# HGRN value projections produced in token-major layout, with the input-projection order, group timing and scratch slots rearranged around them

A Trainium2 kernel in Tile, reviewed for correctness before it was run.

## The reference

~~~python
import jax, jax.numpy as jnp
from jax import lax
import numpy as np
D_MODEL = 2048
BATCH = 1
SEQ = 256
DEPTH = 1
HG_HEADS = 8
HG_KDIM = 128
HG_VDIM = 128
HG_QF = HG_HEADS * HG_KDIM
HG_WIDTH = HG_HEADS * HG_VDIM
HG_CHUNK = 64
AT_HEADS = 16
AT_KV_HEADS = 2
AT_HEAD_DIM = 64
AT_GROUP = AT_HEADS // AT_KV_HEADS
AT_WIDTH = AT_HEADS * AT_HEAD_DIM
AT_KV_WIDTH = AT_KV_HEADS * AT_HEAD_DIM
WINDOW = 128
BLOCK = 128
D_FF = 4 * D_MODEL
EPS = 1e-6
SPLIT_SIZES = (HG_QF, HG_QF, HG_WIDTH, HG_WIDTH, AT_WIDTH, AT_KV_WIDTH, AT_KV_WIDTH, D_MODEL, D_MODEL)
D_IN = sum(SPLIT_SIZES)
kernel_name = "hybrid_hgrn2_swa_sink_gated"
def rmsnorm(x, g):
    xf = x.astype(jnp.float32)
    y = xf * lax.rsqrt(jnp.mean(xf * xf, axis=-1, keepdims=True) + EPS)
    return (y * g.astype(jnp.float32)).astype(x.dtype)
def alibi_slopes(n):
    return jnp.asarray(2.0 ** (-8.0 * (np.arange(n, dtype=np.float32) + 1.0) / n), dtype=jnp.float32)
def hgrn2(q, f_logit, i, lb):
    bsz, t_len, _ = q.shape
    n_chunks = t_len // HG_CHUNK
    c = HG_CHUNK
    lb = lb.astype(jnp.float32)
    qf = jax.nn.silu(q.astype(jnp.float32))
    fg = lb + (1.0 - lb) * jax.nn.sigmoid(f_logit.astype(jnp.float32))
    kf = 1.0 - fg
    logf = jnp.log(fg)
    def chunks(a, d):
        return a.reshape(bsz, n_chunks, c, HG_HEADS, d).transpose(0, 1, 3, 2, 4)
    q_c = chunks(qf, HG_KDIM)
    k_c = chunks(kf, HG_KDIM)
    g_c = chunks(logf, HG_KDIM)
    v_c = chunks(i.astype(jnp.float32), HG_VDIM)
    cum = jnp.cumsum(g_c, axis=3)
    ref = cum[:, :, :, c // 2 - 1:c // 2]
    a = jnp.einsum('bnhck,bnhsk->bnhcs', q_c * jnp.exp(cum - ref), k_c * jnp.exp(ref - cum))
    causal = jnp.tril(jnp.ones((c, c), dtype=bool))
    a = jnp.where(causal, a, 0.0)
    o_intra = jnp.einsum('bnhcs,bnhsv->bnhcv', a, v_c)
    last = cum[:, :, :, -1:]
    q_out = q_c * jnp.exp(cum)
    k_state = k_c * jnp.exp(last - cum)
    decay_last = jnp.exp(last[:, :, :, 0, :])
    def step(state, xs):
        qo, ks, vs, dl = xs
        o = jnp.einsum('bhck,bhkv->bhcv', qo, state)
        state = dl[..., None] * state + jnp.einsum('bhck,bhcv->bhkv', ks, vs)
        return state, o
    xs = (jnp.moveaxis(q_out, 1, 0), jnp.moveaxis(k_state, 1, 0),
          jnp.moveaxis(v_c, 1, 0), jnp.moveaxis(decay_last, 1, 0))
    s0 = jnp.zeros((bsz, HG_HEADS, HG_KDIM, HG_VDIM), jnp.float32)
    _, o_inter = lax.scan(step, s0, xs)
    o = o_intra + jnp.moveaxis(o_inter, 0, 1)
    return o.transpose(0, 1, 3, 2, 4).reshape(bsz, t_len, HG_HEADS, HG_VDIM)
def swa_sinks(q, k, v, sinks):
    bsz, t_len = q.shape[0], q.shape[1]
    nb = t_len // BLOCK
    qb = q.reshape(bsz, nb, BLOCK, AT_KV_HEADS, AT_GROUP, AT_HEAD_DIM)
    pad = jnp.zeros((bsz, BLOCK, AT_KV_HEADS, AT_HEAD_DIM), k.dtype)
    def band(a):
        ap = jnp.concatenate([pad, a], axis=1).reshape(bsz, nb + 1, BLOCK, AT_KV_HEADS, AT_HEAD_DIM)
        return jnp.concatenate([ap[:, :-1], ap[:, 1:]], axis=2)
    kb = band(k)
    vb = band(v)
    scale = AT_HEAD_DIM ** -0.5
    s = jnp.einsum('bnqhgd,bnkhd->bnhgqk', qb, kb).astype(jnp.float32) * scale
    qi = jnp.arange(BLOCK)[:, None]
    kj = jnp.arange(2 * BLOCK)[None, :]
    dist = qi + BLOCK - kj
    in_band = (dist >= 0) & (dist < WINDOW)
    blk = jnp.arange(nb)[:, None, None]
    valid = in_band[None] & ((blk > 0) | (kj[None] >= BLOCK))
    slopes = alibi_slopes(AT_HEADS)
    bias = -slopes[:, None, None] * dist.astype(jnp.float32)[None]
    s = s + bias.reshape(AT_KV_HEADS, AT_GROUP, BLOCK, 2 * BLOCK)[None, None]
    s = jnp.where(valid[None, :, None, None], s, -jnp.inf)
    sink = sinks.astype(jnp.float32).reshape(AT_KV_HEADS, AT_GROUP)[None, None, :, :, None, None]
    m = jnp.maximum(jnp.max(s, axis=-1, keepdims=True), sink)
    p = jnp.exp(s - m)
    p = p / (jnp.sum(p, axis=-1, keepdims=True) + jnp.exp(sink - m))
    o = jnp.einsum('bnhgqk,bnkhd->bnqhgd', p.astype(v.dtype), vb)
    return o.reshape(bsz, t_len, AT_WIDTH)
def setup_inputs(seed: int = 0) -> dict:
    key = jax.random.key(seed)
    ks = jax.random.split(key, 14)
    f32 = jnp.float32
    L = DEPTH
    return {
        "x": jax.random.normal(ks[0], (BATCH, SEQ, D_MODEL), f32),
        "norm_mix": 1.0 + 0.1 * jax.random.normal(ks[1], (L, D_MODEL), f32),
        "w_in": jax.random.normal(ks[2], (L, D_MODEL, D_IN), f32) * D_MODEL ** -0.5,
        "lb_logits": 0.5 * jax.random.normal(ks[3], (L, HG_QF), f32),
        "hg_norm": 1.0 + 0.1 * jax.random.normal(ks[4], (L, HG_VDIM), f32),
        "q_norm": 1.0 + 0.1 * jax.random.normal(ks[5], (L, AT_HEAD_DIM), f32),
        "k_norm": 1.0 + 0.1 * jax.random.normal(ks[6], (L, AT_HEAD_DIM), f32),
        "sinks": 0.5 * jax.random.normal(ks[7], (L, AT_HEADS), f32),
        "w_hg_out": jax.random.normal(ks[8], (L, HG_WIDTH, D_MODEL), f32) * HG_WIDTH ** -0.5,
        "w_at_out": jax.random.normal(ks[9], (L, AT_WIDTH, D_MODEL), f32) * AT_WIDTH ** -0.5,
        "w_out": jax.random.normal(ks[10], (L, D_MODEL, D_MODEL), f32) * D_MODEL ** -0.5,
        "norm_ffn": 1.0 + 0.1 * jax.random.normal(ks[11], (L, D_MODEL), f32),
        "w_up": jax.random.normal(ks[12], (L, D_MODEL, D_FF), f32) * D_MODEL ** -0.5,
        "w_down": jax.random.normal(ks[13], (L, D_FF, D_MODEL), f32) * (0.5 * D_FF ** -0.5),
    }
def reference(x, norm_mix, w_in, lb_logits, hg_norm, q_norm, k_norm, sinks,
              w_hg_out, w_at_out, w_out, norm_ffn, w_up, w_down):
    bsz, t_len, _ = x.shape
    lbp = jax.nn.softmax(lb_logits.astype(jnp.float32), axis=0)
    lower_bounds = jnp.cumsum(lbp, axis=0) - lbp[0:1]
    offsets = [int(v) for v in np.cumsum(SPLIT_SIZES)[:-1]]
    for l in range(DEPTH):
        h = rmsnorm(x, norm_mix[l])
        z = h @ w_in[l]
        hq, hf, hi, hgate, aq, ak, av, g_hg, g_at = jnp.split(z, offsets, axis=-1)
        o_hg = hgrn2(hq, hf, hi, lower_bounds[l]).astype(x.dtype)
        o_hg = rmsnorm(o_hg, hg_norm[l]) * jax.nn.silu(hgate.reshape(bsz, t_len, HG_HEADS, HG_VDIM))
        y_hg = o_hg.reshape(bsz, t_len, HG_WIDTH) @ w_hg_out[l]
        qa = rmsnorm(aq.reshape(bsz, t_len, AT_HEADS, AT_HEAD_DIM), q_norm[l])
        ka = rmsnorm(ak.reshape(bsz, t_len, AT_KV_HEADS, AT_HEAD_DIM), k_norm[l])
        va = av.reshape(bsz, t_len, AT_KV_HEADS, AT_HEAD_DIM)
        y_at = swa_sinks(qa, ka, va, sinks[l]) @ w_at_out[l]
        mixed = jax.nn.sigmoid(g_hg) * y_hg + jax.nn.sigmoid(g_at) * y_at
        x = x + mixed @ w_out[l]
        h2 = rmsnorm(x, norm_ffn[l])
        x = x + jnp.square(jax.nn.relu(h2 @ w_up[l])) @ w_down[l]
    return x
_drawn_inputs = setup_inputs
def setup_inputs(seed=0):
    import zlib
    import numpy as np
    out = dict(_drawn_inputs(seed))
    spreads = {}
    factors = {'q_norm': 3.847, 'k_norm': 3.766, 'sinks': 36.931}
    for name, (base, spread) in spreads.items():
        noise = np.random.default_rng([zlib.crc32(name.encode()), seed]).standard_normal(out[name].shape)
        drawn = base * np.exp(spread * noise) if base else spread * noise
        out[name] = __import__('jax').numpy.asarray(drawn.astype(out[name].dtype))
    for name, factor in factors.items():
        out[name] = (out[name] * factor).astype(out[name].dtype)
    return out
~~~

## The kernel before

This version passed the check below.

Parts that the change does not touch are left out, as marked.

~~~python
import math
from contextlib import ExitStack
import numpy as np
import concourse.bass as bass
import concourse.tile as tile
from concourse import mybir
from concourse._compat import with_exitstack
F32 = mybir.dt.float32
F32R = mybir.dt.float32r
I32 = mybir.dt.int32
AF = mybir.ActivationFunctionType
ALU = mybir.AluOpType
AX = mybir.AxisListType
PSUM = bass.MemoryType.PSUM
P = 128
T = 256
D = 2048
KT = D // P
EPS = 1e-6
HG_HEADS = 8
AT_HEADS = 16
CHUNK = 64
D_FF = 8192
LN2 = math.log(2.0)
N_IN = 74
N_UP = D_FF // P
N_DOWN = D_FF // P
C_ID, C_DIST, C_MASK = 0, 128, 512
R_ONES, R_BLK = 0, 128
C_W = 640
R_W = 256
P_NM, P_NF, P_LB, P_HGN, P_QN, P_KN, P_SINK = 0, 16, 32, 40, 41, 42, 43
P_W = 59
# ... lines 34 to 48 left out
):
    nc = tc.nc
    ctx.enter_context(tc.manual_schedule())
    big = ctx.enter_context(tc.tile_pool(name="big", bufs=1))
    big.tile([P, 224], F32, name="pad0")
    raws = ctx.enter_context(tc.tile_pool(name="raws", bufs=4))
    split = ctx.enter_context(tc.tile_pool(name="split", bufs=3))
    ev = ctx.enter_context(tc.tile_pool(name="ev", bufs=2))
    base = ctx.enter_context(tc.tile_pool(name="base", bufs=1))
    psm = ctx.enter_context(tc.tile_pool(name="psm", bufs=4, space=PSUM))
    pss = ctx.enter_context(tc.tile_pool(name="pss", bufs=4, space=PSUM))
# ... lines 60 to 68 left out
    S_MIX = N_IN
    S_OUT = S_MIX + KT
    S_FF = S_OUT + KT
    S_END = len(chunks)
    AHEAD = 3
    N_START = 4
    T_START = 12
    START_LEAD = 4
    dg = base.tile([P, 2, 2, P], F32R, name="dg")
    cr = base.tile([P, R_W], F32R, name="cr")
    rstd = base.tile([P, T], F32, name="rstd")
    consts = base.tile([P, C_W], F32, name="consts")
    params = base.tile([P, 64], F32, name="params")[:, 0:P_W]
    lb = base.tile([P, HG_HEADS], F32, name="lb")
    omlb = base.tile([P, HG_HEADS], F32, name="omlb")
    kn8 = base.tile([P, 8], F32, name="kn8")[:, 0:1]
    r1 = base.tile([P, 8], F32, name="r1")[:, 0:2]
    sm = base.tile([P, 4, 2], F32, name="sm")
    base.tile([P, 24], F32, name="pad")
# ... lines 88 to 96 left out
    def load(i):
        if i < S_END:
            raw_of[i] = raws.tile([P, KT, P], F32, tag="raw", name=f"raw{i}")
            nc.sync.dma_start(raw_of[i], chunks[i])
    def split_hi(h):
        i, q = divmod(h, 2)
        if N_START <= i < S_END:
            hi = hi_of[h] = split.tile([P, 8, P], F32R, tag="hi", bufs=4, name=f"hi{h}")
            nc.scalar.copy(hi, raw_of[i][:, 8 * q : 8 * q + 8, :])
    def split_lo(h):
        i, q = divmod(h, 2)
        if N_START <= i < S_END:
            lo = lo_of[h] = split.tile([P, 8, P], F32R, tag="lo", bufs=3, name=f"lo{h}")
            nc.vector.tensor_sub(lo, raw_of[i][:, 8 * q : 8 * q + 8, :], hi_of[h].bitcast(F32))
    def split_act(dst, src, copy=nc.scalar.copy):
        copy(dst[..., 0, :], src)
        nc.vector.tensor_sub(dst[..., 1, :], src, dst[..., 0, :].bitcast(F32))
# ... lines 114 to 140 left out
    def psum_main(i):
        return psm.tile([P, 2 * T], F32, tag="mm", name=f"mm{i}")
    def psum_side(n):
        return pss.tile([P, 512], F32, tag="sd", name=n)
    def total(ps, n):
        t = ev.tile([P, T], F32, tag="t", name=f"t{n}")
        s = ev.tile([P, T], F32, tag="s", bufs=3, name=f"s{n}")
# ... lines 148 to 164 left out
    def open_pool(name, bufs):
        st = ExitStack()
        pools[name] = (st, st.enter_context(tc.tile_pool(name=name, bufs=bufs)))
# ... lines 168 to 170 left out
    pe_side, post = {}, {}
    def at_pe(s, f):
        pe_side.setdefault(s, []).append(f)
    def at_post(s, f):
        post.setdefault(s, []).append(f)
    acts = {}
    def new_act(key, tag):
        acts[key] = big.tile([P, KT, 2, T], F32R, tag=tag, name=key)
        return acts[key]
    hT = new_act("hT", "A")
    xs = big.tile([P, KT, 2, T], F32, tag="C", name="xs")
# ... lines 182 to 186 left out
    aqz = ap_pool.tile([P, 8, T], F32, name="aqz")
    akz = ap_pool.tile([P, T], F32, name="akz")
    avz = ap_pool.tile([P, T], F32, name="avz")
    avt = ap_pool.tile([P, 2, P], F32, name="avt")
    start = open_pool("start", 6)
    cr0 = aqz[:, 0, :]
    raw0 = [start.tile([P, KT, P], F32, bufs=1, name=f"raw{i}") for i in range(N_START)]
# ... lines 194 to 222 left out
    def start_split(n):
# ... lines 224 to 229 left out
        hi = start.tile([P, 4, P], F32R, tag="shi", name=f"shi{n}")
        lo = start.tile([P, 4, P], F32R, tag="slo", name=f"slo{n}")
# ... lines 232 to 251 left out
    def sums(ps, lhsT, hi, lo):
        nc.tensor.matmul(ps, lhsT=lhsT, rhs=hi, start=True, stop=False)
        nc.tensor.matmul(ps, lhsT=lhsT, rhs=lo, start=False, stop=True)
    def norm_tok(total_sq, r):
        v, q = sm[:, 1, :], sm[:, 2, :]
# ... lines 257 to 263 left out
        for t in range(2):
            nc.scalar.activation(dg[:, 0, t, :], ident, AF.Copy, scale=r[:, t : t + 1])
            nc.vector.scalar_tensor_tensor(
                dg[:, 1, t, :], ident, r[:, t : t + 1], dg[:, 0, t, :].bitcast(F32), ALU.mult, ALU.subtract
            )
    norm_ps = {}
    def norm_pe(name):
        ps = norm_ps[name] = psum_side(f"rstd{name}")
        sums(ps[:, 0:T], ones, *(dg[:, a].rearrange("p t c -> p (t c)") for a in range(2)))
    def norm_post(name):
        nc.scalar.copy(rstd, norm_ps[name][:, 0:T])
    def squares(t):
        part = xtok[:, 8 * t : 8 * t + 8, :]
        nc.scalar.activation(part, part, AF.Square, accum_out=sm[:, 0, t : t + 1])
    at_post(7, lambda: squares(0))
    at_post(8, lambda: squares(1))
    at_post(8, lower_bounds)
    at_post(9, constants)
    at_post(9, lambda: norm_tok(sm[:, 0, :], r1))
    at_pe(10, lambda: norm_pe("1"))
    at_post(11, lambda: norm_post("1"))
    evac = {}
    def evac_z(ps, n, dst):
        s = total(ps, n)
        nc.gpsimd.tensor_mul(dst, s, rstd)
    hg = {}
    def to_hgrn():
        close_pool("start")
        hg["pool"] = hp = open_pool("hg", 1)
        hg["aT"] = [hp.tile([P, 4, P], F32, name=f"aT{i}") for i in range(2)]
        for t in hg["aT"]:
            nc.gpsimd.memset(t, 0.0)
    def group(g):
        b = 8 * g
        H = (2 * g, 2 * g + 1)
        st = {}
        def g2(n):
            return hg["pool"].tile([P, 2, T], F32, tag="g2", bufs=9, name=f"{n}_{g}")
        def g2r(n):
            return hg["pool"].tile([P, 4, P], F32R, tag="g2", bufs=9, name=f"{n}_{g}")
        def zt():
            if "z" not in st:
                st["z"] = hg["pool"].tile([P, 6, T], F32, tag="z", bufs=2, name=f"z_{g}")
            return st["z"]
        def vt():
            if "vT" not in st:
                st["vT"] = hg["pool"].tile([P, 2, T], F32, tag="vT", name=f"vT_{g}")
            return st["vT"]
        for j in range(6):
            evac[b + j] = [(1, 0, lambda ps, n, j=j: evac_z(ps, n, zt()[:, j, :]))]
        for j in range(2):
            evac[b + 6 + j] = [(1, 0, lambda ps, n, j=j: evac_z(ps, n, vt()[:, j, :]))]
        def post_sig():
            z = zt()
            sg = st["sg"] = hg["pool"].tile([P, 4, T], F32, tag="sg", name=f"sg_{g}")
            nc.scalar.activation(z[:, 0:2, :], z[:, 0:2, :], AF.Sigmoid)
            nc.scalar.activation(sg, z[:, 2:6, :], AF.Sigmoid)
        def post_fg():
            z = zt()
            for i, h in enumerate(H):
                nc.vector.tensor_scalar(
                    z[:, i, :], z[:, i, :], omlb[:, h : h + 1], lb[:, h : h + 1], ALU.mult, ALU.add
                )
            small = st["small"] = hg["pool"].tile([P, 2, T], I32, tag="g2", bufs=9, name=f"small_{g}")
            nc.vector.tensor_scalar(small, z[:, 0:2, :], 2.0**-60, None, ALU.is_lt)
        def post_ln():
            fg = zt()[:, 0:2, :]
            lf, lfb = g2("lf"), g2("lfb")
            nc.scalar.activation(lfb, fg, AF.Ln, scale=2.0**62)
            nc.scalar.activation(lf, fg, AF.Ln)
            nc.scalar.preload_act_table_set("natural_log_exp_and_others")
            st.update(lf=lf, lfb=lfb)
        def post_guard():
            z = zt()
            nc.gpsimd.tensor_scalar(st["lfb"], st["lfb"], -62.0 * LN2, None, ALU.add)
            kf = st["kf"] = g2("kf")
            nc.gpsimd.tensor_scalar(kf, z[:, 0:2, :], -1.0, 1.0, ALU.mult, ALU.add)
            nc.gpsimd.tensor_mul(z[:, 2:6, :], z[:, 2:6, :], st["sg"])
        def scan_view():
            return st["lf"].rearrange("p i (c a r) -> p (i c) a r", c=4, a=8)
        def post_pick():
            nc.vector.copy_predicated(st["lf"], st["small"], st["lfb"])
        def post_runs():
            v = scan_view()
# ... lines 348 to 356 left out
        def chunked(t):
            return t.rearrange("p i (c r) -> p (i c) r", c=4)
        def post_diff():
            c = chunked(st["lf"])
            d1, d2 = st["d1"], st["d2"] = g2("d1"), g2("d2")
            nc.vector.tensor_sub(chunked(d1), c, c[:, :, 31:32].broadcast_to([P, 8, CHUNK]))
            nc.gpsimd.tensor_sub(chunked(d2), c[:, :, 63:64].broadcast_to([P, 8, CHUNK]), c)
        def post_exp1():
            en = st["en"] = g2("en")
            nc.scalar.activation(en, st["d1"], AF.Exp, scale=-1.0)
            nc.scalar.activation(st["d1"], st["d1"], AF.Exp)
        def post_exp2():
            nc.scalar.activation(st["lf"], st["lf"], AF.Exp)
            nc.scalar.activation(st["d2"], st["d2"], AF.Exp)
        def pe9():
            ps = psum_side(f"vtr_{g}")
            for t in range(2):
                for i in range(2):
                    nc.tensor.transpose(
                        ps[:, (2 * t + i) * P : (2 * t + i + 1) * P], st["vT"][:, i, t * P : (t + 1) * P], ident
                    )
            st["ps9"] = ps
        def post9():
            z, kf = zt(), st["kf"]
            q4 = z[:, 2:4, :].rearrange("p i (c r) -> p i c r", c=4)
            k4, grow, rest = (t.rearrange("p i (c r) -> p i c r", c=4) for t in (kf, st["lf"], st["d2"]))
            qq, kk, cross, carry, vtok = (g2(n) for n in ("qq", "kk", "cross", "carry", "vtok"))
            x4 = cross.rearrange("p a (i t c) -> p a i t c", i=2, t=2)
            y4 = carry.rearrange("p a (i t c) -> p a i t c", i=2, t=2)
            nc.vector.tensor_mul(qq, z[:, 2:4, :], st["d1"])
            nc.vector.tensor_mul(kk, kf, st["en"])
            nc.gpsimd.tensor_mul(x4[:, 1], k4[:, :, 0::2, :], rest[:, :, 0::2, :])
            nc.gpsimd.tensor_mul(y4[:, 0, :, 1, :], k4[:, :, 1, :], rest[:, :, 1, :])
            nc.vector.tensor_mul(x4[:, 0], q4[:, :, 1::2, :], grow[:, :, 1::2, :])
            nc.gpsimd.tensor_mul(y4[:, 1, :, 0, :], q4[:, :, 2, :], grow[:, :, 2, :])
            wide = [P, 2, CHUNK]
            nc.gpsimd.tensor_mul(y4[:, 0, :, 0, :], x4[:, 1, :, 0, :], grow[:, :, 1, 63:64].broadcast_to(wide))
            nc.gpsimd.tensor_mul(y4[:, 1, :, 1, :], x4[:, 0, :, 1, :], grow[:, :, 2, 63:64].broadcast_to(wide))
            nc.scalar.copy(vtok.rearrange("p i t -> p (i t)"), st["ps9"])
            st.update(
                qq=qq,
                kk=kk,
                x4=x4,
                y4=carry.rearrange("p a (i c) -> p a i c", i=2),
                vtok=vtok.rearrange("p i (t c) -> p (i t) c", t=2),
            )
        def pe10():
            psk = psum_side(f"kst_{g}")
            psa = psum_side(f"a_{g}")
            x4, y4 = st["x4"], st["y4"]
            for t in range(2):
                for i in range(2):
                    o = (2 * t + i) * P
                    for r in range(2):
                        tok = slice(t * P + r * CHUNK, t * P + (r + 1) * CHUNK)
                        nc.tensor.matmul(
                            psa[r * CHUNK : (r + 1) * CHUNK, o + r * CHUNK : o + (r + 1) * CHUNK],
                            lhsT=st["kk"][:, i, tok],
                            rhs=st["qq"][:, i, tok],
                            start=True,
                            stop=True,
                        )
                    nc.tensor.matmul(
                        psa[0:CHUNK, o + CHUNK : o + P], lhsT=x4[:, 1, i, t, :], rhs=x4[:, 0, i, t, :], start=True, stop=True
                    )
            for i in range(2):
                nc.tensor.transpose(psk[:, i * P : (i + 1) * P], y4[:, 0, i, :], ident)
            st.update(psk=psk, psa=psa)
        def post10():
            aT = hg["aT"][g % 2]
            kst = st["kst"] = hg["pool"].tile([P, 2, P], F32, tag="kst", name=f"kst_{g}")
            nc.scalar.copy(kst, st["psk"][:, 0:T].rearrange("p (n c) -> p n c", n=2))
            psa = st["psa"].rearrange("p (n c) -> p n c", n=4)
            for r in range(2):
                rows, cols = slice(r * CHUNK, (r + 1) * CHUNK), slice(r * CHUNK, P)
                nc.vector.copy_predicated(
                    aT[rows, :, cols],
                    mask[rows, cols].unsqueeze(1).broadcast_to([CHUNK, 4, P - r * CHUNK]),
                    psa[rows, :, cols],
                )
            st["aT"] = aT
        def pe11():
            ps = st["psS"] = psum_side(f"kv_{g}")
            for i in range(2):
                nc.tensor.matmul(
                    ps[:, i * P : (i + 1) * P], lhsT=st["kst"][:, i, :], rhs=st["vtok"][:, i, :], start=True, stop=True
                )
        def post11():
            S = st["S"] = hg["pool"].tile([P, 2, P], F32, tag="S", name=f"S_{g}")
            nc.scalar.copy(S, st["psS"][:, 0:T].rearrange("p (n c) -> p n c", n=2))
        def pe12():
            ps = psum_side(f"o_{g}")
            for i in range(2):
                for t in range(2):
                    o = i * T + t * P
                    nc.tensor.matmul(
                        ps[:, o : o + P],
                        lhsT=st["vtok"][:, 2 * t + i, :],
                        rhs=st["aT"][:, 2 * t + i, :],
                        start=True,
                        stop=t == 0,
                    )
                nc.tensor.matmul(ps[:, o : o + P], lhsT=st["S"][:, i, :], rhs=st["y4"][:, 1, i, :], start=False, stop=True)
            st["pso"] = ps
        def post12():
            o = st["o"] = hg["pool"].tile([P, 2, T], F32, tag="o", name=f"o_{g}")
            sq = st["sq"] = g2("osq")
            hi = st["sqh"] = g2r("osqh")
            ps = st["pso"].rearrange("p (i t) -> p i t", i=2)
# ... lines 466 to 477 left out
        def pe13():
            ps = psum_side(f"oms_{g}")
            sums(ps, ones, *(st[n].rearrange("p n c -> p (n c)") for n in ("sqh", "sql")))
            st["psn"] = ps
        def post13():
            st["v"] = mean_eps(st["psn"].rearrange("p (i t) -> p i t", i=2), P, g2("ov"))
        def post13b():
            st["r"] = rsqrt_start(st["v"], g2, f"o{g}")
        def post14():
            o = st["o"]
# ... lines 488 to 491 left out
        for kind, off, f in (
            (at_post, 13, post_sig),
            (at_post, 14, post_fg),
            (at_post, 15, post_ln),
            (at_post, 16, post_guard),
            (at_post, 17, post_pick),
            (at_post, 18, post_runs),
            (at_post, 19, post_scan),
            (at_post, 20, post_diff),
            (at_pe, 20, pe9),
            (at_post, 21, post_exp1),
            (at_post, 22, post_exp2),
            (at_post, 23, post9),
            (at_pe, 25, pe10),
            (at_post, 26, post10),
            (at_pe, 27, pe11),
            (at_post, 28, post11),
            (at_pe, 29, pe12),
            (at_post, 30, post12),
            (at_post, 31, post12b),
            (at_pe, 32, pe13),
            (at_post, 33, post13),
            (at_post, 34, post13b),
            (at_post, 36, post14),
            (at_post, 37, post15),
        ):
            kind(16 * g + off + (g == 0), f)
    for g in range(4):
        group(g)
    gp = {}
    def to_gates():
        close_pool("hg")
        gp["gates"] = open_pool("gates", 1)
        gp["g"] = gp["gates"].tile([P, 2, 2 * D], F32, name="gates_t")
        gp["at"] = open_pool("at", 2)
        gp["kd"] = gp["at"].tile([P, 2, 2, T], F32R, bufs=1, name="kd")
    S_AK, S_AV, S_AQ, S_G = 32, 33, 34, 42
    T_GATES = 91
    evac[S_AK] = [(1, 0, lambda ps, n: evac_z(ps, n, akz))]
    evac[S_AV] = [(1, 0, lambda ps, n: evac_z(ps, n, avz))]
    for j in range(8):
        evac[S_AQ + j] = [(1, 0, lambda ps, n, j=j: evac_z(ps, n, aqz[:, j, :]))]
    def avpe():
        gp["avps"] = psum_side("avps")
        for t in range(2):
            nc.tensor.transpose(gp["avps"][:, t * P : (t + 1) * P], avz[:, t * P : (t + 1) * P], ident)
    def avpost():
        nc.scalar.copy(avt, gp["avps"][:, 0:T].rearrange("p (t d) -> p t d", t=2))
    at_pe(2 * S_AV + 4, avpe)
    at_post(2 * S_AV + 5, avpost)
    def qknorm(s, z, gain, n, name, late=0):
        st = {}
        def new(m, dt=F32):
            return hg["pool"].tile([P, 512], dt, tag="g2", bufs=9, name=m)[:, 0:n]
        def a():
            sq, hi = st["sq"], st["hi"] = new(f"nq_{name}"), new(f"nh_{name}", F32R)
            nc.scalar.activation(hi, z, AF.Square)
            nc.gpsimd.tensor_mul(sq, z, z)
        def a2():
            st["lo"] = new(f"nl_{name}", F32R)
            nc.vector.tensor_sub(st["lo"], st["sq"], st["hi"].bitcast(F32))
        def b():
            st["ps"] = psum_side(f"nps_{name}")
            sums(st["ps"][:, 0:n], blk64, st["hi"], st["lo"])
        def c():
# ... lines 557 to 563 left out
        at_post(s + 1, a2)
        at_pe(s + 2 + late, b)
        at_post(s + 3 + late, c)
        at_post(s + 4 + late, c2)
        at_post(s + 5 + late, d)
    halves = (slice(0, 64), slice(64, P))
    def stack_k():
        kd = gp["kd"]
        for n, own in enumerate(halves):
            for r in halves:
                nc.scalar.copy(kd[r, n, 0, :], akz[own, :])
        for n, own in enumerate(halves):
            for r in halves:
                nc.vector.tensor_sub(kd[r, n, 1, :], akz[own, :], kd[own, n, 0, :].bitcast(F32))
    qs = {}
    def stack_q(j):
        t = qs[j] = gp["at"].tile([P, 2, T], F32R, tag="qs", bufs=3, name=f"qs_{j}")
        for n, own in enumerate(halves):
            nc.scalar.copy(t[own, n, :], aqz[own, j, :])
        for n, own in enumerate(halves):
            nc.vector.tensor_sub(t[halves[1 - n], n, :], aqz[own, j, :], t[own, n, :].bitcast(F32))
    qknorm(68, akz, kn8, T, "k", late=2)
    at_post(T_GATES, stack_k)
    for j, t in enumerate((74, 78, 82, 85)):
        qknorm(t, aqz[:, 2 * j : 2 * j + 2, :].rearrange("p j t -> p (j t)"), qng, 512, f"q{j}")
    def pair(j, s):
        st = {}
        heads = (j, j + 8)
        def pool():
            return gp["at"]
        def a():
            st["ps"] = []
            for n in range(2):
                ps = psum_side(f"s_{j}_{n}")
                kd = gp["kd"]
                for m in range(2):
                    nc.tensor.matmul(
                        ps[:, P : P + T], lhsT=qs[j][:, n, P:T], rhs=kd[:, n, m, :], start=m == 0, stop=m == 1
                    )
                for m in range(2):
                    nc.tensor.matmul(
                        ps[:, 0:P], lhsT=qs[j][:, n, 0:P], rhs=kd[:, n, m, 0:P], start=m == 0, stop=m == 1
                    )
                st["ps"].append(ps)
        def a2():
            sc = pool().tile([P, 2, 384], F32, tag="sc", name=f"sc_{j}")
            mx = pool().tile([P, 2, 16], F32, tag="mx", name=f"mx_{j}")[:, :, 0:2]
            for n, h in enumerate(heads):
                nc.vector.scalar_tensor_tensor(
                    sc[:, n, :],
                    dist,
                    float(np.float32(2.0 ** (-8.0 * (h + 1.0) / AT_HEADS))),
                    st["ps"][n][:, 0:384],
                    ALU.mult,
# ... lines 618 to 620 left out
            nc.vector.tensor_reduce(mx[:, :, 1:2], sc[:, :, P:384], AX.X, ALU.max)
            for n, h in enumerate(heads):
                nc.vector.tensor_scalar(
                    mx[:, n, :], mx[:, n, :], params[:, P_SINK + h : P_SINK + h + 1], -1.0, ALU.max, ALU.mult
                )
            st.update(sc=sc, mx=mx)
        def b():
            sc, mx = st["sc"], st["mx"]
            sm = pool().tile([P, 2, 16], F32, tag="sm", name=f"sm_{j}")[:, :, 0:2]
            es = pool().tile([P, 2, 16], F32, tag="es", name=f"es_{j}")[:, :, 0:2]
            for n, h in enumerate(heads):
                for q, sl in enumerate((slice(0, P), slice(P, 384))):
                    nc.scalar.activation(
# ... lines 634 to 637 left out
        def b2():
# ... lines 639 to 641 left out
            for n in range(2):
                nc.gpsimd.tensor_scalar(sc[:, n, 0:P], sc[:, n, 0:P], sm[:, n, 0:1], None, ALU.mult)
                nc.scalar.activation(sc[:, n, P:384], sc[:, n, P:384], AF.Copy, scale=sm[:, n, 1:2])
        def c():
            st["pt"] = []
            for n in range(2):
                ps = psum_side(f"pt_{j}_{n}")
                for m in range(3):
                    nc.tensor.transpose(
                        ps[:, m * P : (m + 1) * P], st["sc"][:, n, m * P : (m + 1) * P], ident
                    )
                st["pt"].append(ps)
        def c2():
            pT = pool().tile([P, 2, 384], F32, tag="pT", bufs=1, name=f"pT_{j}")
            nc.scalar.copy(pT[:, 0, :], st["pt"][0][:, 0:384])
            nc.vector.tensor_copy(pT[:, 1, :], st["pt"][1][:, 0:384])
            st["pT"] = pT
        def d():
            ps = psum_side(f"po_{j}")
            for n in range(2):
                r = slice(64 * n, 64 * n + 64)
                nc.tensor.matmul(ps[r, 0:T], lhsT=avt[:, 0, r], rhs=st["pT"][:, n, 0:T], start=True, stop=False)
            for n in range(2):
                r = slice(64 * n, 64 * n + 64)
                nc.tensor.matmul(ps[r, P:T], lhsT=avt[:, 1, r], rhs=st["pT"][:, n, T:384], start=False, stop=True)
            st["po"] = ps
        def d2():
            split_act(acts["oact"][:, 8 + j], st["po"][:, 0:T])
        at_post(s - 1, lambda: stack_q(j))
        at_pe(s, a)
        at_post(s + 1, a2)
        at_post(s + 2, b)
        at_post(s + 3, b2)
        at_pe(s + 5, c)
        at_post(s + 6, c2)
        at_pe(s + 8, d)
        at_post(s + 9, d2)
    for j in range(8):
        pair(j, 93 + 6 * j)
    T_SIG = 2 * S_G + 55
    def evac_gate(ps, n):
        for t in range(2):
            dst = gp["g"][:, t, 512 * n : 512 * n + 512]
            nc.scalar.activation(dst, ps[t], AF.Sigmoid if n >= 6 else AF.Copy, scale=r1[:, t : t + 1])
    def sig_gate(n):
        for t in range(2):
            v = gp["g"][:, t, 512 * n : 512 * n + 512]
            nc.scalar.activation(v, v, AF.Sigmoid)
    for n in range(8):
        evac[S_G + 4 * n + 3] = [(1, 0, lambda ps, i, n=n: evac_gate(ps, n))]
    for n in range(6):
        at_post(T_SIG + n, lambda n=n: sig_gate(n))
    def open_mix():
        close_pool("at")
# ... lines 696 to 698 left out
    def mix_tok(ps, n, b):
        y = mixing[n, b] = gp["mx"].tile([P, 2, 512], F32, tag=f"y{b}", name=f"y{b}_{n}")
# ... lines 701 to 705 left out
    def mix_turn(n):
        mixing[n] = []
        for m in range(2):
            ps = psum_side(f"mt_{n}_{m}")
            for i in range(2):
                for t in range(2):
                    o = (2 * i + t) * P
                    f = (2 * m + i) * P
                    nc.tensor.transpose(ps[:, o : o + P], mixing[n, 0][:, t, f : f + P], ident)
            mixing[n].append(ps)
    def mix_split(n):
        for m, ps in enumerate(mixing[n]):
            j = 4 * n + 2 * m
            split_act(acts["mixT"][:, j : j + 2], ps.rearrange("p (j t) -> p j t", j=2))
    for n in range(4):
        for b in range(2):
            evac[S_MIX + 4 * n + 2 * b + 1] = [(1, 0, lambda ps, i, n=n, b=b: mix_tok(ps, n, b))]
        done = 2 * (S_MIX + 4 * n + 3) + 1
        at_pe(done + 2, lambda n=n: mix_turn(n))
        at_post(done + 3, lambda n=n: mix_split(n))
    def open_ff():
        close_pool("mx")
# ... lines 728 to 730 left out
        gp["x2"] = p.tile([P, 2, D], F32, name="x2")
        acts["h2"] = p.tile([P, KT, 2, T], F32R, name="h2")
        gp["sq"] = p.tile([P, 512], F32, name="sqt")
        gp["ss"] = p.tile([P, 2, 4], F32, name="ss")
        gp["r2"] = p.tile([P, 2], F32, name="r2")
# ... lines 736 to 746 left out
    def turn(n):
        gp["tr"] = []
        for m in range(2):
            ps = psum_side(f"tr_{n}_{m}")
            for i in range(2):
                j = 4 * n + 2 * m + i
                for t in range(2):
                    o = (2 * i + t) * P
                    nc.tensor.transpose(ps[:, o : o + P], gp["x2"][:, t, j * P : (j + 1) * P], ident)
            gp["tr"].append(ps)
    def next_act(n):
        h2 = acts["h2"]
        for m, ps in enumerate(gp["tr"]):
            for i in range(2):
                j = 4 * n + 2 * m + i
                g = params[:, P_NF + j : P_NF + j + 1]
                src = ps[:, T * i : T * i + T]
                nc.scalar.activation(h2[:, j, 0, :], src, AF.Copy, scale=g)
                nc.vector.scalar_tensor_tensor(
                    h2[:, j, 1, :], src, g, h2[:, j, 0, :].bitcast(F32), ALU.mult, ALU.subtract
# ... lines 767 to 771 left out
    for n in range(4):
        done = 2 * (S_OUT + 4 * n + 3) + 1
        evac[S_OUT + 4 * n + 3] = [
            (1, 0, lambda ps, i, n=n: add_tok(ps, n)),
            (1, 0, lambda ps, i, n=n: square_tok(n)),
        ]
        at_pe(done + 1, lambda n=n: turn(n))
        at_post(done + 2, lambda n=n: next_act(n))
    at_post(2 * S_FF + 2, second_norm)
    at_pe(2 * S_FF + 3, lambda: norm_pe("2"))
    at_post(2 * S_FF + 4, lambda: norm_post("2"))
    def evac_up(k):
        box = {}
# ... lines 785 to 787 left out
        def q(ps, n):
            nc.scalar.activation(box["s"], box["s"], AF.Square)
            split_act(acts[f"u{k // 16}"][:, k % 16], box["s"], nc.gpsimd.tensor_copy)
        return [(1, 0, f), (1, 1, q)]
    def evac_down(n, half):
        def f(ps, i):
            add_tok(ps, n)
            if half == 1:
                for t in range(2):
                    cols = slice(512 * n, 512 * n + 512)
                    nc.sync.dma_start(out[t, :, cols], gp["x2"][:, t, cols])
        return [(1, 0, f)]
    jobs = []
    for i in range(S_G):
        jobs.append(("one", lambda: hT, evac[i]))
    for i in range(S_G, N_IN):
        c = (i - S_G) % 4
        jobs.append(("tok", lambda: hT, evac.get(i), 4 * c, c == 0, c == 3))
    for i in range(KT):
        c = i % 4
        jobs.append(("tok", lambda: acts["oact"], evac.get(S_MIX + i), 4 * c, c % 2 == 0, c % 2 == 1))
    for i in range(KT):
        c = i % 4
        jobs.append(("tok", lambda: acts["mixT"], evac.get(S_OUT + i), 4 * c, c == 0, c == 3))
    for half in range(2):
        for k in range(32):
            jobs.append(("one", lambda: acts["h2"], evac_up(k)))
        for n in range(4):
            for c in range(8):
                jobs.append(
                    (
                        "tok",
                        lambda c=c: acts[f"u{c // 4}"],
                        evac_down(n, half) if c == 7 else None,
                        4 * (c % 4),
                        c == 0,
                        c == 7,
                    )
                )
    assert len(jobs) == S_END
    ticks = list(range(2 * S_END))
    for m in (2 * S_FF,):
# ... lines 830 to 834 left out
    def finish(ef, half, tick, ps, i):
        for which, delay, f in ef or ():
            if which == half:
                due.setdefault(tick + delay, []).append(lambda f=f: f(ps, i))
    start_ps = []
    for tick in range(2 * S_END + 2):
        i, odd = divmod(tick, 2)
        if not odd:
            if i >= N_START:
                load(i + AHEAD)
            for key, tag in fresh.get(i, ()):
                new_act(key, tag)
        if tick == 2 * N_START:
            to_hgrn()
        if tick == T_GATES:
            to_gates()
        if tick == 2 * S_OUT + 3:
# ... lines 852 to 867 left out
        elif i < S_END:
# ... lines 869 to 884 left out
            if S_G <= i < N_IN:
                t0 = max(t0, T_GATES + 1)
            finish(ef, odd, t0, ps, i)
        for f in post.get(tick, []):
            f()
        for f in pe_side.get(tick, []):
            f()
    close_pool("ff")
_PROGRAM_INPUTS = ("xT", "x_tok", "par", "cst", "csr", "w_in_t", "w_mix_t", "w_out_t", "w_up_t", "w_down_t")
def _constants():
    c = np.zeros((P, C_W), np.float32)
    r = np.zeros((P, R_W), np.float32)
    i = np.arange(P)
    s, q = i[:, None], i[None, :]
    same = (s // CHUNK) == (q // CHUNK)
    neg = np.float32(-3.0e38)
    own = np.where(s >= q, -(s - q), neg)
    prev = np.where(q > s, -(s + P - q), neg)
    c[:, C_ID : C_ID + P] = np.eye(P, dtype=np.float32)
    c[:, C_DIST : C_DIST + P] = own
    c[:, C_DIST + P : C_DIST + 2 * P] = prev
# ... lines 906 to 908 left out
    r[:, R_BLK : R_BLK + P] = same
    return c, r
def _tiles(w):
    k, f = w.shape
    return np.ascontiguousarray(w.reshape(k // P, P, f // P, P).transpose(2, 1, 0, 3))
def _rows(w):
    k, f = w.shape
    w = w.reshape(k // (4 * P), 4, P, f // 512, 512).transpose(3, 0, 2, 1, 4)
    return np.ascontiguousarray(w).reshape(-1, P, KT, P)
def _layout(inputs):
    g = {n: np.asarray(v) for n, v in inputs.items()}
    x = g["x"].reshape(T, D)
    xT = np.ascontiguousarray(x.reshape(T, KT, P).transpose(2, 1, 0))
    par = np.empty((P, P_W), np.float32)
    par[:, P_NM : P_NM + KT] = g["norm_mix"].reshape(KT, P).T
    par[:, P_NF : P_NF + KT] = g["norm_ffn"].reshape(KT, P).T
    par[:, P_LB : P_LB + HG_HEADS] = g["lb_logits"].reshape(HG_HEADS, P).T
    par[:, P_HGN] = g["hg_norm"].reshape(P)
    par[:, P_QN] = np.tile(g["q_norm"].reshape(64), 2)
    par[:, P_KN] = np.tile(g["k_norm"].reshape(64), 2)
    par[:, P_SINK : P_SINK + AT_HEADS] = g["sinks"].reshape(1, AT_HEADS)
    perm = np.concatenate(
        [np.concatenate([np.arange(64 * j, 64 * j + 64), np.arange(64 * (j + 8), 64 * (j + 8) + 64)]) for j in range(8)]
    )
    o_q, o_f, o_i, o_g, o_aq, o_ak, o_av, o_hg = 0, 1024, 2048, 3072, 4096, 5120, 5248, 5376
    order = []
    for gr in range(4):
        for o in (o_f, o_q, o_g, o_i):
            order.append(np.arange(o + 256 * gr, o + 256 * gr + 256))
    order.append(np.arange(o_ak, o_ak + 128))
    order.append(np.arange(o_av, o_av + 128))
    order.append(o_aq + perm)
    order = np.concatenate(order)
    w_in = g["w_in"].reshape(D, -1)
    w_in_t = np.concatenate([_tiles(w_in[:, order]), _rows(w_in[:, o_hg:])], axis=0)
    w_mix = np.concatenate([g["w_hg_out"].reshape(1024, D), g["w_at_out"].reshape(1024, D)[perm]], axis=0)
    w_down = g["w_down"].reshape(2, D_FF // 2, D)
    w_down_t = np.concatenate([_rows(w_down[0]), _rows(w_down[1])], axis=0)
    cst, csr = _constants()
    return {
        "xT": xT,
        "x_tok": np.ascontiguousarray(x.reshape(2, P, D)),
        "par": par,
        "cst": cst,
        "csr": csr,
        "w_in_t": w_in_t,
        "w_mix_t": _rows(w_mix),
        "w_out_t": _rows(g["w_out"].reshape(D, D)),
        "w_up_t": _tiles(g["w_up"].reshape(D, D_FF)),
        "w_down_t": w_down_t,
    }
def kernel(**inputs):
# ... lines 961 to 964 left out
    args = [
        nc.dram_tensor(n, arrays[n].shape, mybir.dt.from_np(arrays[n].dtype), kind="ExternalInput").ap()
        for n in _PROGRAM_INPUTS
    ]
    out = nc.dram_tensor("out", (2, P, D), F32, kind="ExternalOutput").ap()
    with tile.TileContext(nc) as tc:
        trunk_kernel(tc, *args, out)
    r = _run(nc, [arrays], core_ids=[0])
    return np.ascontiguousarray(r.results[0]["out"]).reshape(1, T, D)
~~~

## The change

The change computes the HGRN values directly in token-major form. Two four-chunk "tok" jobs produce 512 value columns each, and they are evacuated with the per-token scale `r1`, so the per-group PE transposes and the PSUM copies behind them disappear. The input projection is reordered so that attention K and V come early, right after the first group's heads, and their norm and transpose run while the PE has room. Group starts, the gate-pool switch and the pair schedule are retimed, and the shared `g2` scratch tag grows from 9 to 13 slots for the new overlap.

~~~diff
--- before.py
+++ after.py
@@ -292,28 +292,35 @@
         hg["pool"] = hp = open_pool("hg", 1)
         hg["aT"] = [hp.tile([P, 4, P], F32, name=f"aT{i}") for i in range(2)]
         for t in hg["aT"]:
             nc.gpsimd.memset(t, 0.0)
+    HG_AT = (0, 12, 18, 28)
+    HG_LATE = (1, 0, 4, 0)
+    S_V = (8, 24)
+    vts = {}
+    def evac_v(ps, n):
+        v = vts[n] = hg["pool"].tile([P, 2, 512], F32, tag="vt", name=f"vt_{n}")
+        for t in range(2):
+            nc.scalar.activation(v[:, t, :], ps[t], AF.Copy, scale=r1[:, t : t + 1])
+    for n in range(2):
+        evac[S_V[n] + 3] = [(1, 0, lambda ps, i, n=n: evac_v(ps, n))]
     def group(g):
-        b = 8 * g
+        b = HG_AT[g]
         H = (2 * g, 2 * g + 1)
         st = {}
         def g2(n):
-            return hg["pool"].tile([P, 2, T], F32, tag="g2", bufs=9, name=f"{n}_{g}")
+            return hg["pool"].tile([P, 2, T], F32, tag="g2", bufs=13, name=f"{n}_{g}")
         def g2r(n):
-            return hg["pool"].tile([P, 4, P], F32R, tag="g2", bufs=9, name=f"{n}_{g}")
+            return hg["pool"].tile([P, 4, P], F32R, tag="g2", bufs=13, name=f"{n}_{g}")
         def zt():
             if "z" not in st:
                 st["z"] = hg["pool"].tile([P, 6, T], F32, tag="z", bufs=2, name=f"z_{g}")
             return st["z"]
-        def vt():
-            if "vT" not in st:
-                st["vT"] = hg["pool"].tile([P, 2, T], F32, tag="vT", name=f"vT_{g}")
-            return st["vT"]
+        def vtok(t, i):
+            o = (2 * (g % 2) + i) * P
+            return vts[g // 2][:, t, o : o + P]
         for j in range(6):
             evac[b + j] = [(1, 0, lambda ps, n, j=j: evac_z(ps, n, zt()[:, j, :]))]
-        for j in range(2):
-            evac[b + 6 + j] = [(1, 0, lambda ps, n, j=j: evac_z(ps, n, vt()[:, j, :]))]
         def post_sig():
             z = zt()
             sg = st["sg"] = hg["pool"].tile([P, 4, T], F32, tag="sg", name=f"sg_{g}")
             nc.scalar.activation(z[:, 0:2, :], z[:, 0:2, :], AF.Sigmoid)
@@ -323,9 +330,9 @@
             for i, h in enumerate(H):
                 nc.vector.tensor_scalar(
                     z[:, i, :], z[:, i, :], omlb[:, h : h + 1], lb[:, h : h + 1], ALU.mult, ALU.add
                 )
-            small = st["small"] = hg["pool"].tile([P, 2, T], I32, tag="g2", bufs=9, name=f"small_{g}")
+            small = st["small"] = hg["pool"].tile([P, 2, T], I32, tag="g2", bufs=13, name=f"small_{g}")
             nc.vector.tensor_scalar(small, z[:, 0:2, :], 2.0**-60, None, ALU.is_lt)
         def post_ln():
             fg = zt()[:, 0:2, :]
             lf, lfb = g2("lf"), g2("lfb")
@@ -367,21 +374,13 @@
             nc.scalar.activation(st["d1"], st["d1"], AF.Exp)
         def post_exp2():
             nc.scalar.activation(st["lf"], st["lf"], AF.Exp)
             nc.scalar.activation(st["d2"], st["d2"], AF.Exp)
-        def pe9():
-            ps = psum_side(f"vtr_{g}")
-            for t in range(2):
-                for i in range(2):
-                    nc.tensor.transpose(
-                        ps[:, (2 * t + i) * P : (2 * t + i + 1) * P], st["vT"][:, i, t * P : (t + 1) * P], ident
-                    )
-            st["ps9"] = ps
         def post9():
             z, kf = zt(), st["kf"]
             q4 = z[:, 2:4, :].rearrange("p i (c r) -> p i c r", c=4)
             k4, grow, rest = (t.rearrange("p i (c r) -> p i c r", c=4) for t in (kf, st["lf"], st["d2"]))
-            qq, kk, cross, carry, vtok = (g2(n) for n in ("qq", "kk", "cross", "carry", "vtok"))
+            qq, kk, cross, carry = (g2(n) for n in ("qq", "kk", "cross", "carry"))
             x4 = cross.rearrange("p a (i t c) -> p a i t c", i=2, t=2)
             y4 = carry.rearrange("p a (i t c) -> p a i t c", i=2, t=2)
             nc.vector.tensor_mul(qq, z[:, 2:4, :], st["d1"])
             nc.vector.tensor_mul(kk, kf, st["en"])
@@ -391,15 +390,13 @@
             nc.gpsimd.tensor_mul(y4[:, 1, :, 0, :], q4[:, :, 2, :], grow[:, :, 2, :])
             wide = [P, 2, CHUNK]
             nc.gpsimd.tensor_mul(y4[:, 0, :, 0, :], x4[:, 1, :, 0, :], grow[:, :, 1, 63:64].broadcast_to(wide))
             nc.gpsimd.tensor_mul(y4[:, 1, :, 1, :], x4[:, 0, :, 1, :], grow[:, :, 2, 63:64].broadcast_to(wide))
-            nc.scalar.copy(vtok.rearrange("p i t -> p (i t)"), st["ps9"])
             st.update(
                 qq=qq,
                 kk=kk,
                 x4=x4,
                 y4=carry.rearrange("p a (i c) -> p a i c", i=2),
-                vtok=vtok.rearrange("p i (t c) -> p (i t) c", t=2),
             )
         def pe10():
             psk = psum_side(f"kst_{g}")
             psa = psum_side(f"a_{g}")
@@ -438,9 +435,9 @@
         def pe11():
             ps = st["psS"] = psum_side(f"kv_{g}")
             for i in range(2):
                 nc.tensor.matmul(
-                    ps[:, i * P : (i + 1) * P], lhsT=st["kst"][:, i, :], rhs=st["vtok"][:, i, :], start=True, stop=True
+                    ps[:, i * P : (i + 1) * P], lhsT=st["kst"][:, i, :], rhs=vtok(0, i), start=True, stop=True
                 )
         def post11():
             S = st["S"] = hg["pool"].tile([P, 2, P], F32, tag="S", name=f"S_{g}")
             nc.scalar.copy(S, st["psS"][:, 0:T].rearrange("p (n c) -> p n c", n=2))
@@ -450,9 +447,9 @@
                 for t in range(2):
                     o = i * T + t * P
                     nc.tensor.matmul(
                         ps[:, o : o + P],
-                        lhsT=st["vtok"][:, 2 * t + i, :],
+                        lhsT=vtok(t, i),
                         rhs=st["aT"][:, 2 * t + i, :],
                         start=True,
                         stop=t == 0,
                     )
@@ -497,9 +494,8 @@
             (at_post, 17, post_pick),
             (at_post, 18, post_runs),
             (at_post, 19, post_scan),
             (at_post, 20, post_diff),
-            (at_pe, 20, pe9),
             (at_post, 21, post_exp1),
             (at_post, 22, post_exp2),
             (at_post, 23, post9),
             (at_pe, 25, pe10),
@@ -514,9 +510,9 @@
             (at_post, 34, post13b),
             (at_post, 36, post14),
             (at_post, 37, post15),
         ):
-            kind(16 * g + off + (g == 0), f)
+            kind(2 * b + off + HG_LATE[g], f)
     for g in range(4):
         group(g)
     gp = {}
     def to_gates():
@@ -524,10 +520,10 @@
         gp["gates"] = open_pool("gates", 1)
         gp["g"] = gp["gates"].tile([P, 2, 2 * D], F32, name="gates_t")
         gp["at"] = open_pool("at", 2)
         gp["kd"] = gp["at"].tile([P, 2, 2, T], F32R, bufs=1, name="kd")
-    S_AK, S_AV, S_AQ, S_G = 32, 33, 34, 42
-    T_GATES = 91
+    S_AK, S_AV, S_AQ, S_G = 6, 7, 34, 42
+    T_GATES = 93
     evac[S_AK] = [(1, 0, lambda ps, n: evac_z(ps, n, akz))]
     evac[S_AV] = [(1, 0, lambda ps, n: evac_z(ps, n, avz))]
     for j in range(8):
         evac[S_AQ + j] = [(1, 0, lambda ps, n, j=j: evac_z(ps, n, aqz[:, j, :]))]
@@ -541,9 +537,9 @@
     at_post(2 * S_AV + 5, avpost)
     def qknorm(s, z, gain, n, name, late=0):
         st = {}
         def new(m, dt=F32):
-            return hg["pool"].tile([P, 512], dt, tag="g2", bufs=9, name=m)[:, 0:n]
+            return hg["pool"].tile([P, 512], dt, tag="g2", bufs=13, name=m)[:, 0:n]
         def a():
             sq, hi = st["sq"], st["hi"] = new(f"nq_{name}"), new(f"nh_{name}", F32R)
             nc.scalar.activation(hi, z, AF.Square)
             nc.gpsimd.tensor_mul(sq, z, z)
@@ -581,9 +577,9 @@
         for n, own in enumerate(halves):
             nc.scalar.copy(t[own, n, :], aqz[own, j, :])
         for n, own in enumerate(halves):
             nc.vector.tensor_sub(t[halves[1 - n], n, :], aqz[own, j, :], t[own, n, :].bitcast(F32))
-    qknorm(68, akz, kn8, T, "k", late=2)
+    qknorm(30, akz, kn8, T, "k")
     at_post(T_GATES, stack_k)
     for j, t in enumerate((74, 78, 82, 85)):
         qknorm(t, aqz[:, 2 * j : 2 * j + 2, :].rearrange("p j t -> p (j t)"), qng, 512, f"q{j}")
     def pair(j, s):
@@ -676,9 +672,9 @@
         at_post(s + 6, c2)
         at_pe(s + 8, d)
         at_post(s + 9, d2)
     for j in range(8):
-        pair(j, 93 + 6 * j)
+        pair(j, 95 + 6 * j)
     T_SIG = 2 * S_G + 55
     def evac_gate(ps, n):
         for t in range(2):
             dst = gp["g"][:, t, 512 * n : 512 * n + 512]
@@ -798,9 +794,13 @@
                     nc.sync.dma_start(out[t, :, cols], gp["x2"][:, t, cols])
         return [(1, 0, f)]
     jobs = []
     for i in range(S_G):
-        jobs.append(("one", lambda: hT, evac[i]))
+        c = i - S_V[i >= S_V[1]]
+        if 0 <= c < 4:
+            jobs.append(("tok", lambda: hT, evac.get(i), 4 * c, c == 0, c == 3))
+        else:
+            jobs.append(("one", lambda: hT, evac[i]))
     for i in range(S_G, N_IN):
         c = (i - S_G) % 4
         jobs.append(("tok", lambda: hT, evac.get(i), 4 * c, c == 0, c == 3))
     for i in range(KT):
@@ -930,18 +930,27 @@
     perm = np.concatenate(
         [np.concatenate([np.arange(64 * j, 64 * j + 64), np.arange(64 * (j + 8), 64 * (j + 8) + 64)]) for j in range(8)]
     )
     o_q, o_f, o_i, o_g, o_aq, o_ak, o_av, o_hg = 0, 1024, 2048, 3072, 4096, 5120, 5248, 5376
-    order = []
-    for gr in range(4):
-        for o in (o_f, o_q, o_g, o_i):
-            order.append(np.arange(o + 256 * gr, o + 256 * gr + 256))
-    order.append(np.arange(o_ak, o_ak + 128))
-    order.append(np.arange(o_av, o_av + 128))
-    order.append(o_aq + perm)
-    order = np.concatenate(order)
     w_in = g["w_in"].reshape(D, -1)
-    w_in_t = np.concatenate([_tiles(w_in[:, order]), _rows(w_in[:, o_hg:])], axis=0)
+    def heads(gr):
+        return _tiles(w_in[:, np.concatenate([np.arange(o + 256 * gr, o + 256 * gr + 256) for o in (o_f, o_q, o_g)])])
+    def values(n):
+        return _rows(w_in[:, o_i + 512 * n : o_i + 512 * n + 512])
+    w_in_t = np.concatenate(
+        [
+            heads(0),
+            _tiles(w_in[:, o_ak : o_hg]),
+            values(0),
+            heads(1),
+            heads(2),
+            values(1),
+            heads(3),
+            _tiles(w_in[:, o_aq + perm]),
+            _rows(w_in[:, o_hg:]),
+        ],
+        axis=0,
+    )
     w_mix = np.concatenate([g["w_hg_out"].reshape(1024, D), g["w_at_out"].reshape(1024, D)[perm]], axis=0)
     w_down = g["w_down"].reshape(2, D_FF // 2, D)
     w_down_t = np.concatenate([_rows(w_down[0]), _rows(w_down[1])], axis=0)
     cst, csr = _constants()
~~~

## The check

The check is the build for the chip, then a run in the instruction-level simulator with its race detector on. The run must end, and the outputs must be finite and agree with the reference within bounds. The ways it can end:

A. it passes
B. a data race: two accesses to the same memory (SBUF, PSUM or DRAM) that nothing orders, a PSUM bank conflict among them
C. a semaphore race: a wait that different increments can meet, or an increment or clear that is not ordered with a wait and can change what the wait sees
D. deadlock or hang: instructions wait on each other for ever, whether the build finds the cycle, the simulator stops, or the run times out
E. NaN or inf turns up in an output or on the way
F. wrong values: finite, but they differ from the reference by more than the check allows
G. a read of memory that was never written or still holds another tile's data, or an access out of bounds
H. the build refuses the kernel: no space, an operand or instruction that the hardware rules do not allow, or a check of the builder such as low-precision accumulation
I. the chip stops the program with an error

## The review, before the run

**Weight order against job indices.** The pieces hold 6+2+4+6+6+4+6+8+32 = 74 chunks, which equals `N_IN`.
- Heads start at 0, 12, 18 and 28, matching `HG_AT`. K and V are 6 and 7, values are 8–11 and 24–27, and queries are 34–41.
- `w_in[:, o_ak : o_hg]` is 256 columns, so two tiles. `_rows` of 512 columns gives four chunks.
- `c = i - S_V[i >= S_V[1]]` selects exactly 8–11 and 24–27. Every "one" index still has an `evac` entry. Safe.

**Value indexing.** Head 2g+i lies at column 256·(g%2)+128·i of block g//2, which is `o = (2 * (g % 2) + i) * P`. The old `st["vtok"][:, 2t+i]` becomes `vtok(t, i)`, and pe11's old index `i` is t=0. `evac_v` scales by `r1` as `evac_gate` does, and `r1` is made at tick 9. Safe.

**`vt`, one slot.** `vt_0` is written near tick 24 and first read by group 0's pe11 at 28. Its last read is group 1's pe12 at 24+29 = 53. `vt_1` is first written near 56 and first read at 67. Safe.

**`z`, two slots.** `z_2` starts near 37–38. The old spacing bounds the last use of `z_0` by about off 31, so tick 32. `z_3` starts near 57–58 against about 55 for `z_1`, the same gap as before. Safe.

**Other single-slot tags.** `o` lives 31–38, 54–61, 70–77 and 86–93. `sg`, `kst` and `S` are also disjoint.

**`g2`, 13 slots.** The worst tick is 79.
- Group 3 holds lf, kf, d1, d2 and en. Query norm 0 holds its mean plus k rsqrt tiles. Query norm 1 holds two. That is 8+k.
- post9 adds qq, kk, cross and carry, while d1 and en free up after the first two multiplies. The peak is 10+k.
- This fits for k ≤ 3. The rsqrt helper is not shown, but the old nine-slot schedule suggests it is small.

**PSUM.** A "tok" job takes two of four `mm` banks. Chunk 8 can take the banks of chunks 4 and 5, which are evacuated by then. Side banks peak at about three: pe10 needs two at 81, and the norm bank from 80 is read in the posts of 81, before the side PE work. Safe.

**SBUF.** The hg pool becomes 4+26+12+4+4+1+1+2 = 54 KiB. The start pool in the same place needs 32+24 = 56 KiB. Safe.

**Early K and V.** `rstd` is ready at 11, `akz` and `avz` arrive near 14 and 16, `avpe` is at 18 and `qknorm(30, ...)` follows. `akz` and `avt` sit in `ap_pool`, so they survive until `stack_k` and the pairs.

**Least trusted place.** Group 3's post15 falls at 2·28+37 = 93, which equals `T_GATES`.
- `to_gates()` runs near the head of that tick and closes "hg". post15's body is hidden, but it almost surely reads `st["o"]` from that pool to fill `oact`.
- The tile() calls in `to_gates` claim nothing until first write. post15 was registered before `stack_k`, so its reads are emitted before the first write to `kd`, and gate evacuation waits for `T_GATES + 1`.
- If releases follow all accessors, the new tiles wait for post15 and there is no cycle: post15's ACT copy precedes `kd`'s copy on ACT, and its VectorE subtraction needs only that copy.
- The likely layout also puts `o` at 52–54 KiB, beyond the 51.75 KiB of gates plus at.
- A builder that rejects any access after a pool closes would stop here.

**Pairs.** A two-tick shift ends d2 at 146, before the mix chunks at 148. `open_mix`'s tick is hidden, but d2 itself reads nothing from the `at` pool.

**Numerics.** The value product uses the same split-precision path and per-token scale as the gates.

Chances: A 0.64, B 0.05, C 0.01, D 0.09, E 0.02, F 0.04, G 0.06, H 0.08, I 0.01.

Forecast: A

## The result

The version passed the check. It also gave the right result on a Trainium2 chip.

## An earlier try

An earlier version of this change deadlocked:

~~~text
DeadlockException: Deadlock detected!
Tile nq_q1_2444 (needed by I-2447, InstTensorTensor from kernel.py::545) is waiting for a slot of tag 'g2' of pool 'hg' (bufs=9); all of that tag's slots are held by d1_3_2375, d2_3_2376, en_3_2404, kf_3_2241, lf_3_2207, nh_q1_2445, nv_q0_2407, r_nq0_2439, t_nq0_2440.
Tile raw45_2623 (needed by I-2624, InstDMACopy from kernel.py::100) is waiting for a slot of tag 'raw' of pool 'raws' (bufs=4); all of that tag's slots are held by raw41_2344, raw42_2409, raw43_2485, raw44_2554.
Tile hi85_2556 (needed by I-2557, InstTensorCopy from kernel.py::105) is waiting for a slot of tag 'hi' of pool 'split' (bufs=4); all of that tag's slots are held by hi81_2411, hi82_2448, hi83_2487, hi84_2516.
If the tiles on a line above must be live at the same time, raise bufs= for their tag or give some of them another tag.
  line 979, in kernel: with tile.TileContext(nc) as tc:
~~~

From that version to this one:

~~~diff
--- before.py
+++ after.py
@@ -302,21 +302,21 @@
         for t in range(2):
             nc.scalar.activation(v[:, t, :], ps[t], AF.Copy, scale=r1[:, t : t + 1])
     for n in range(2):
         evac[S_V[n] + 3] = [(1, 0, lambda ps, i, n=n: evac_v(ps, n))]
     def group(g):
         b = HG_AT[g]
         H = (2 * g, 2 * g + 1)
         st = {}
         def g2(n):
-            return hg["pool"].tile([P, 2, T], F32, tag="g2", bufs=9, name=f"{n}_{g}")
+            return hg["pool"].tile([P, 2, T], F32, tag="g2", bufs=13, name=f"{n}_{g}")
         def g2r(n):
-            return hg["pool"].tile([P, 4, P], F32R, tag="g2", bufs=9, name=f"{n}_{g}")
+            return hg["pool"].tile([P, 4, P], F32R, tag="g2", bufs=13, name=f"{n}_{g}")
         def zt():
             if "z" not in st:
                 st["z"] = hg["pool"].tile([P, 6, T], F32, tag="z", bufs=2, name=f"z_{g}")
             return st["z"]
         def vtok(t, i):
             o = (2 * (g % 2) + i) * P
             return vts[g // 2][:, t, o : o + P]
         for j in range(6):
             evac[b + j] = [(1, 0, lambda ps, n, j=j: evac_z(ps, n, zt()[:, j, :]))]
@@ -325,19 +325,19 @@
             sg = st["sg"] = hg["pool"].tile([P, 4, T], F32, tag="sg", name=f"sg_{g}")
             nc.scalar.activation(z[:, 0:2, :], z[:, 0:2, :], AF.Sigmoid)
             nc.scalar.activation(sg, z[:, 2:6, :], AF.Sigmoid)
         def post_fg():
             z = zt()
             for i, h in enumerate(H):
                 nc.vector.tensor_scalar(
                     z[:, i, :], z[:, i, :], omlb[:, h : h + 1], lb[:, h : h + 1], ALU.mult, ALU.add
                 )
-            small = st["small"] = hg["pool"].tile([P, 2, T], I32, tag="g2", bufs=9, name=f"small_{g}")
+            small = st["small"] = hg["pool"].tile([P, 2, T], I32, tag="g2", bufs=13, name=f"small_{g}")
             nc.vector.tensor_scalar(small, z[:, 0:2, :], 2.0**-60, None, ALU.is_lt)
         def post_ln():
             fg = zt()[:, 0:2, :]
             lf, lfb = g2("lf"), g2("lfb")
             nc.scalar.activation(lfb, fg, AF.Ln, scale=2.0**62)
             nc.scalar.activation(lf, fg, AF.Ln)
             nc.scalar.preload_act_table_set("natural_log_exp_and_others")
             st.update(lf=lf, lfb=lfb)
         def post_guard():
@@ -516,35 +516,35 @@
         group(g)
     gp = {}
     def to_gates():
         close_pool("hg")
         gp["gates"] = open_pool("gates", 1)
         gp["g"] = gp["gates"].tile([P, 2, 2 * D], F32, name="gates_t")
         gp["at"] = open_pool("at", 2)
         gp["kd"] = gp["at"].tile([P, 2, 2, T], F32R, bufs=1, name="kd")
     S_AK, S_AV, S_AQ, S_G = 6, 7, 34, 42
-    T_GATES = 91
+    T_GATES = 93
     evac[S_AK] = [(1, 0, lambda ps, n: evac_z(ps, n, akz))]
     evac[S_AV] = [(1, 0, lambda ps, n: evac_z(ps, n, avz))]
     for j in range(8):
         evac[S_AQ + j] = [(1, 0, lambda ps, n, j=j: evac_z(ps, n, aqz[:, j, :]))]
     def avpe():
         gp["avps"] = psum_side("avps")
         for t in range(2):
             nc.tensor.transpose(gp["avps"][:, t * P : (t + 1) * P], avz[:, t * P : (t + 1) * P], ident)
     def avpost():
         nc.scalar.copy(avt, gp["avps"][:, 0:T].rearrange("p (t d) -> p t d", t=2))
     at_pe(2 * S_AV + 4, avpe)
     at_post(2 * S_AV + 5, avpost)
     def qknorm(s, z, gain, n, name, late=0):
         st = {}
         def new(m, dt=F32):
-            return hg["pool"].tile([P, 512], dt, tag="g2", bufs=9, name=m)[:, 0:n]
+            return hg["pool"].tile([P, 512], dt, tag="g2", bufs=13, name=m)[:, 0:n]
         def a():
             sq, hi = st["sq"], st["hi"] = new(f"nq_{name}"), new(f"nh_{name}", F32R)
             nc.scalar.activation(hi, z, AF.Square)
             nc.gpsimd.tensor_mul(sq, z, z)
         def a2():
             st["lo"] = new(f"nl_{name}", F32R)
             nc.vector.tensor_sub(st["lo"], st["sq"], st["hi"].bitcast(F32))
         def b():
             st["ps"] = psum_side(f"nps_{name}")
@@ -667,19 +667,19 @@
         at_pe(s, a)
         at_post(s + 1, a2)
         at_post(s + 2, b)
         at_post(s + 3, b2)
         at_pe(s + 5, c)
         at_post(s + 6, c2)
         at_pe(s + 8, d)
         at_post(s + 9, d2)
     for j in range(8):
-        pair(j, 93 + 6 * j)
+        pair(j, 95 + 6 * j)
     T_SIG = 2 * S_G + 55
     def evac_gate(ps, n):
         for t in range(2):
             dst = gp["g"][:, t, 512 * n : 512 * n + 512]
             nc.scalar.activation(dst, ps[t], AF.Sigmoid if n >= 6 else AF.Copy, scale=r1[:, t : t + 1])
     def sig_gate(n):
         for t in range(2):
             v = gp["g"][:, t, 512 * n : 512 * n + 512]
             nc.scalar.activation(v, v, AF.Sigmoid)
~~~

## Which parts matter

Each of these was run through the same check:

- the change without its part at lines 327 to 383 (from `small = st["small"] = hg["pool"].tile([P, 2, T], I32, tag="g2", bufs=9`) of the kernel before: was refused by the build ("AssertionError: In a pool, same tags must have the same bufs, align_bytes and offset, but bufs 13 != 9 or align_bytes 32 != 32 or offset None != None for g2 /   line 988, in kernel: trunk_kernel(tc, *args, out) /   line 897, in trunk_kernel: f()")

## Why

**The `g2` slots decide it.** The earlier try kept `bufs=9` and deadlocked at build.

Group 3 now starts at 2·28 = 56 instead of 48, so its post9 falls at tick 79 instead of 71. The query norms still start at 74 and 78.

In code order:
- By tick 77, group 3 has written lf, kf, d1, d2 and en.
- Query norm 0 has written nv_q0, r_nq0 and t_nq0 by tick 78.
- Query norm 1 then writes nh_q1 and asks for nq_q1. The body that registers `a` is left out, but the tile numbers fit tick 78.

That makes 5 + 3 + 2 = 10 tiles for nine slots, and the nine names in the message match. The waiter, nq_q1, stands in the code before what would free the holders. Group 3's five tiles are released only by post9 at 79, and nh_q1 by later parts of the norm. The release of norm 0's three tiles lies in left-out lines, apparently at 79. post9 cannot overtake, because its qq has the same tag and comes after nq_q1 in code. The `raw45` and `hi85` lines carry higher instruction numbers and read as the wake of this wait; that is inference.

**Why 13 is enough.** Ten tiles are live before post9.
- qq, kk and cross take slots 11 to 13.
- carry is the fourteenth name. It takes the slot of d1 or en, whose last readers are the two VectorE multiplies that stand before it: `nc.vector.tensor_mul(qq, z[:, 2:4, :], st["d1"])` and the one for kk.

Every wait counted here points backwards in code. By the same count at least 12 tiles are live, and 10 slots look too few. Sizes 10, 11 and 12 were not run.

**The number must be the same at every site.** With the part at lines 327 to 383 left out, `small` kept 9 and the build stopped: "same tags must have the same bufs, ... bufs 13 != 9". This shows nothing about the other lines of that part.

**The pool switch.** Group 3's post15 is at 56 + 37 = 93. With `T_GATES = 91`, "hg" would have been closed and `stack_k` coded before post14 and post15. At 93 the pool still closes earlier in the same tick, but post15 was registered before `stack_k`, so it is coded before the first write of `kd`. Gate evacuations wait for `T_GATES + 1`. The passing run shows this order is accepted. Whether 91 fails by itself with 13 slots was not run; the earlier message names no `kd`.

**The single `vt` slot.** vt_0 is last read by group 1's pe12 at 24 + 29 = 53. vt_1 is first written after chunk 27, at about tick 56. A second value block placed a few chunks earlier would put the writer before the reader in code, and the slot wait could close a cycle (not run).

**`z` with two slots.** z_3 is first written about 34 ticks after group 1's base, as before. z_2 comes four ticks later than it did, so the old bounds still cover both.

**Layout and scale.** The pieces 6+2+4+6+6+4+6+8+32 give 74 chunks and meet `HG_AT`, `S_AK`, `S_V` and `S_AQ`. `vtok(t, i)` picks column 256·(g%2) + 128·i of block g//2, and `evac_v` scales each token by `r1`. A swapped piece would give finite wrong values (not run).

**Not settled.** The bodies of post12b, post14, post15 and the rsqrt helper are left out, as is what the two-tick move of the pairs contributes alone.

## On a chip

A simulator pass alone leaves open the chip's own numerics. Here the result states that the kernel also gave the right result on a Trainium2 chip. Nothing shown says whether it became faster there.

## The review in hindsight

The review was right, and the step that decided it was the `g2` count at tick 79: "Query norm 0 holds its mean plus k rsqrt tiles", with a peak of 10+k against 13. The earlier deadlock fills in k. Its holders include nv_q0, r_nq0 and t_nq0, so k = 2 and the peak is 12. The same list shows no tile of group 2, which the review had left out of the count.

Two steps were thin. The support for a small k, "the old nine-slot schedule suggests it is small", was a guess about left-out lines; the count only needed k ≤ 3, and that held. The review also does not state that every `g2` site in the diff carries the same `bufs`. The left-out run shows that one site at 9 is refused by the build. All the sites printed in the diff read 13, so the conclusion stands.

It gave its least trust to post15 meeting `T_GATES`. That was a fair choice, since the earlier try had the switch two ticks before post15. Its argument, registration order before the first write of `kd`, agrees with the pass, but no run tests that place alone.

## What to carry to other kernels

When a stage is moved in a hand-timed schedule, recount the live tiles of every shared tag at the ticks where it now overlaps other users. The earlier try failed because ten tiles met nine slots after an eight-tick shift. For each tile beyond the slot count, check that the release it needs is coded before its own first write. When `bufs` of a shared tag changes, change it at every `tile()` call with that tag in that pool, because the build refuses a mixture.
